# A change to a kernel

A Trainium2 kernel in Tile for eight cores. Each change is traced through the code before it is run; then its result is given, and at the end why.

## The inputs

From the reference program:

~~~python
D_MODEL = 1024
BATCH = 1
SEQ = 256
DEPTH = 2
DIFF_QK_DIM = 64
DIFF_V_DIM = 2 * DIFF_QK_DIM
N_DIFF_HEADS = (D_MODEL // 2) // DIFF_V_DIM
DIFF_WIDTH = N_DIFF_HEADS * DIFF_V_DIM
SG_GROUP_DIM = 128
N_SG_GROUPS = (D_MODEL // 2) // SG_GROUP_DIM
SG_WIDTH = N_SG_GROUPS * SG_GROUP_DIM
MIX_WIDTH = DIFF_WIDTH + SG_WIDTH
CHUNK = 128
QK_COLS = N_DIFF_HEADS * 2 * DIFF_QK_DIM
IN_COLS = 2 * QK_COLS + DIFF_WIDTH + 2 * SG_WIDTH
ROPE_THETA = 10000.0
Q_BLOCK = 128
N_EXPERT_GROUPS = 4
EXPERTS_PER_GROUP = 8
N_EXPERTS = N_EXPERT_GROUPS * EXPERTS_PER_GROUP
TOP_K_IN_GROUP = 2
D_EXPERT = 512
DEEPNORM_ALPHA = (2.0 * DEPTH) ** 0.25
DEEPNORM_BETA = (8.0 * DEPTH) ** -0.25
LN_EPS = 1e-5
ADA_SCALE = 0.1
kernel_name = "hymba_diffattn_sgmlp_hmoe_deepnorm"
~~~

The reference program's inputs, by name, type and shape, before any split over the cores:

~~~text
x: bfloat16 [1, 256, 1024]
c: bfloat16 [1, 1024]
w_ada: bfloat16 [2, 1024, 6144]
b_ada: bfloat16 [2, 6144]
w_in: bfloat16 [2, 1024, 2560]
lambda_q1: bfloat16 [2, 64]
lambda_k1: bfloat16 [2, 64]
lambda_q2: bfloat16 [2, 64]
lambda_k2: bfloat16 [2, 64]
subln_g: bfloat16 [2, 128]
sg_ln_g: bfloat16 [2, 4, 128]
sg_ln_b: bfloat16 [2, 4, 128]
w_spatial: bfloat16 [2, 4, 128, 128]
b_spatial: bfloat16 [2, 4, 128]
w_out: bfloat16 [2, 1024, 1024]
ln1_g: bfloat16 [2, 1024]
ln1_b: bfloat16 [2, 1024]
w_group: bfloat16 [2, 1024, 4]
b_group: bfloat16 [2, 4]
w_router: bfloat16 [2, 4, 1024, 8]
b_router: bfloat16 [2, 4, 8]
w_gate: bfloat16 [2, 32, 1024, 512]
w_up: bfloat16 [2, 32, 1024, 512]
w_down: bfloat16 [2, 32, 512, 1024]
ln2_g: bfloat16 [2, 1024]
ln2_b: bfloat16 [2, 1024]
~~~

## The kernel

This version passes the check below. Parts that the changes do not touch are left out, as marked.

~~~python
import math
import numpy as np
import ml_dtypes
import concourse.bass as bass
import concourse.tile as tile
from concourse import mybir
BF = mybir.dt.bfloat16
F32 = mybir.dt.float32
ALU = mybir.AluOpType
ACTF = mybir.ActivationFunctionType
AX = mybir.AxisListType
G8 = [list(range(8))]
ALPHA = math.sqrt(2.0)
EPS = 1e-5
C = 64
DEPTH = 2
NEG = -1e30
_ALL = ("core_a", "core_b", "hbm")
_GRP = ("core_a", "core_b")
def input_shard_spec():
    return {
        "w_ada": (None, None, _ALL),
# ... lines 23 to 34 left out
def _tables():
    inv = 1.0 / (10000.0 ** (np.arange(0, 64, 2, dtype=np.float32) / 64))
    ang = np.arange(256, dtype=np.float32)[:, None] * inv[None, :]
    cos, sin = np.cos(ang).astype(np.float32), np.sin(ang).astype(np.float32)
    rope = np.zeros((2, 128, 193), np.float32)
    for h in range(2):
        for j, hh in enumerate((h, 0, 1)):
            rope[h, :, j * 64:j * 64 + 32] = cos[hh * 128:(hh + 1) * 128]
            rope[h, :, j * 64 + 32:j * 64 + 64] = sin[hh * 128:(hh + 1) * 128]
        rope[h, :, 192] = h * 128
    return rope.reshape(2 * 128, 193)
def kernel(tc, ins, outs):
# ... lines 47 to 52 left out
    def depend(late, early):
        tc.add_manual_dep(late.ins, early.ins.name,
                          mybir.DependencyInfo(mybir.DependencyClass.Sync, mybir.DependencyReason.DATA),
                          reason="weight stream order")
    def order(late, early):
        tc.add_manual_dep(late.ins, early.ins.name,
                          mybir.DependencyInfo(mybir.DependencyClass.NoSync, mybir.DependencyReason.DATA),
                          reason="issue order")
# ... lines 61 to 65 left out
    ):
        def bank(dt=F32, name="bank"):
            return pp.tile([128, 512 if dt == F32 else 1024], dt, name=name, tag="bank")
        issued = []
        gate_inst = [None]
        def stream(dst, src_):
            d = nc.sync.dma_start(out=dst, in_=src_)
            if len(issued) >= 6:
                depend(d, issued[-4])
            if gate_inst[0] is not None:
                depend(d, gate_inst[0])
            issued.append(d)
            return d
        pending = []
        def pump(n, gate=None):
            gate_inst[0] = gate
            for _ in range(min(n, len(pending))):
                pending.pop(0)()
            gate_inst[0] = None
        ada = [[None, None], [None, None]]
# ... lines 86 to 88 left out
        def plan_ada(l):
            src_ = ins["w_ada"][l].rearrange("(k p) n -> p k n", p=128)
            for i in range(2):
                for j in range(2):
                    def go(i=i, j=j):
                        if j == 0:
                            ada[l][i] = wp.tile([128, 4, 768], BF, name=f"ada{l}{i}", tag="ada", bufs=2)
                        stream(ada[l][i][:, 2 * j:2 * j + 2], src_[:, 4 * i + 2 * j:4 * i + 2 * j + 2, :])
                    pending.append(go)
        def plan_win(l):
            src_ = ins["w_in"][l].rearrange("(k p) (j g c) -> p k j g c", p=128, j=5, g=4)
            for i in range(2):
                for k in range(4):
                    def go(i=i, k=k):
                        if k == 0:
                            win[l][i] = wp.tile([128, 4, 5, 128], BF, name=f"win{l}{i}", tag="win", bufs=2)
                        stream(win[l][i][:, k],
                               src_[:, 4 * i + k, :, bass.ds(grp, 1), :].rearrange("p j g c -> p j (g c)"))
                    pending.append(go)
        def plan_wout(l):
            def go():
                wout[l] = cp.tile([128, 8, 128], BF, name=f"wout{l}")
                stream(wout[l][:], ins["w_out"][l].rearrange("(k p) n -> p k n", p=128))
            pending.append(go)
        wall = wp.tile([128, 12, 4096], BF, name="wall")
        NAMES = ("w_gate", "w_up", "w_down")
        def plan_expert(l, e, names=("w_gate", "w_up", "w_down")):
            for nm in names:
                kk = 8 if nm != "w_down" else 4
                n_ = 512 if nm != "w_down" else 1024
                src_ = ins[nm][l, e].rearrange("(k p) n -> p k n", p=128)
                s = kk // 4
                for j in range(4):
                    def go(nm=nm, j=j, s=s, src_=src_, kk=kk, n_=n_):
                        experts[l, e, nm] = wall[:, e * 3 + NAMES.index(nm)].rearrange("p (k n) -> p k n", n=n_)
                        stream(experts[l, e, nm][:, s * j:s * j + s], src_[:, s * j:s * j + s, :])
                    pending.append(go)
        def plan_pair(l, p):
            for e in (2 * p, 2 * p + 1):
                plan_expert(l, e, ("w_gate", "w_up"))
            for e in (2 * p, 2 * p + 1):
                plan_expert(l, e, ("w_down",))
# ... lines 131 to 133 left out
        crow = cp.tile([20, 128], BF, name="crow")
        small(out=crow[0:8, :], in_=ins["c"][0, :].rearrange("(k p) -> k p", p=128))
        small(out=crow[8:20, :], in_=ins["b_ada"].rearrange("l (k p) -> (l k) p", p=128))
        xt = sp.tile([128, 2, 1024], BF, name="xt", tag="big", bufs=4)
        for h in range(2):
            stream(xt[:, h], ins["x"][0, h * 128:(h + 1) * 128, :])
        dif = cp.tile([128, 256], BF, name="dif")
        nc.gpsimd.iota(dif[:], [[1, 256]], base=0, channel_multiplier=-1, allow_small_or_imprecise_dtypes=True)
        cb = cp.tile([128, 512], BF, name="cb")
        ident, strict, iota, causal = (cb[:, i * 128:(i + 1) * 128] for i in range(4))
        nc.gpsimd.iota(iota, [[1, 128]], base=0, channel_multiplier=0, allow_small_or_imprecise_dtypes=True)
        for dst, op in ((ident, ALU.is_equal), (strict, ALU.is_gt), (causal, ALU.is_ge)):
            nc.vector.tensor_scalar(dst, dif[:, 0:128], 0.0, None, op)
        ccol = cp.tile([128, 8], BF, name="ccol")
        rows = cp.tile([72, 128], BF, name="rows")
        mini = nc.gpsimd.dma_start
        for i, nm in enumerate(("ln1_g", "ln1_b", "ln2_g", "ln2_b")):
            mini(out=rows[i * 16:(i + 1) * 16, :], in_=ins[nm].rearrange("l (k p) -> (l k) p", p=128))
# ... lines 152 to 155 left out
        lamt = cp.tile([2, 4, 64], BF, name="lamt")
# ... lines 157 to 165 left out
        ones = cp.tile([128, 128], BF, name="ones")
        nc.vector.memset(ones[:], 1.0)
        inv = cp.tile([128, 1], BF, name="inv")
        nc.vector.memset(inv[:], 1.0 / 1024)
        thr = cp.tile([1, 3, 4], F32, name="thr")
        for i in range(3):
            nc.vector.memset(thr[:, i], float(C * (i + 1)))
        rkey = cp.tile([1, 12], F32, name="rkey")
        nc.vector.tensor_scalar(rkey[:], iota[0:1, 0:12], -1.0, 100.0, ALU.mult, ALU.add)
        mhalf = cp.tile([128, 2], F32, name="mhalf")
        nc.vector.memset(mhalf[:], -0.5)
        cps = bank(BF, "cps")
        nc.tensor.transpose(cps[:, 0:20], crow[:], ident[0:20, 0:20])
        nc.scalar.activation(ccol[:], cps[:, 0:8], ACTF.Silu)
        bada = cp.tile([128, 12], F32, name="bada")
        nc.vector.tensor_copy(bada[:], cps[:, 8:20])
        cols = cp.tile([128, 72], F32, name="cols")
        def lncol(i, l):
            return cols[:, i * 16 + l * 8:i * 16 + l * 8 + 8]
        def allgather(dst, src, stream):
            with tc.collective(replica_groups=G8, shared_outs=[dst], sems=1, stream=stream) as cc:
                (s,) = cc.sems
                inc = cc.remote_dma_broadcast_einops(dst, src, remote_sem=s, repeat="R p f -> S p R f")
                cc.wait_inc(s, inc, acquire=[dst])
        def alltoall(dst, src, stream):
            with tc.collective(replica_groups=G8, shared_outs=[dst], sems=1, stream=stream) as cc:
                (s,) = cc.sems
                inc = cc.remote_dma_broadcast_einops(dst, src, remote_sem=s, rearrange="R p S f -> S p R f")
                cc.wait_inc(s, inc, acquire=[dst])
        def keep_warm(n, name, cols=512):
            ps = bank(F32, f"warm_{name}")
            for i in range(n):
                nc.tensor.matmul(ps[:, 0:cols], ident, cb[:, 0:cols], start=True, stop=True)
        mods = []
        own6 = []
        def modulation(l, behind=None):
            hv = []
            for i in range(2):
                mp = bank(F32, f"modp{l}{i}")
                for j in range(6):
                    for k in range(4):
                        mm = nc.tensor.matmul(mp[:, j:j + 1], ada[l][i][:, k, j * 128:(j + 1) * 128],
                                              ccol[:, 4 * i + k:4 * i + k + 1], start=(k == 0), stop=(k == 3))
                        if behind is not None:
                            order(mm, behind)
                hv.append(mp)
            mine = cp.tile([128, 6], F32, name=f"modm{l}")
            nc.vector.tensor_tensor(mine[:], hv[0][:, 0:6], bada[:, 6 * l:6 * l + 6], ALU.add)
            m = nc.vector.tensor_tensor(mine[:], mine[:], hv[1][:, 0:6], ALU.add)
            mall = cp.tile([128, 8, 6], F32, name=f"moda{l}")
            allgather(mall[:], mine[:], "mod")
            mods.append(mall[:].rearrange("p r j -> p (r j)"))
            return m
        def own_mod(l, behind=None):
            o6 = cp.tile([128, 6], F32, name=f"own6{l}")
            d = nc.vector.tensor_scalar(o6[:].unsqueeze(2),
                                        mods[l].rearrange("p (b k) -> p b k", k=8)[:, :, bass.ds(pid, 1)],
                                        1.0, None, ALU.add)
            if behind is not None:
                order(d, behind)
            own6.append(o6)
        def affine(l, sh, sc, ln, lnl, name, behind=None):
            A = sp.tile([128, 8], F32, name=f"A_{name}", tag=f"A_{name}")
            B = sp.tile([128, 8], F32, name=f"B_{name}", tag=f"B_{name}")
            scm = mods[l][:, sc * 8:sc * 8 + 8]
            shm = mods[l][:, sh * 8:sh * 8 + 8]
            d = nc.vector.tensor_scalar(A[:], scm, 1.0, None, ALU.add)
            if behind is not None:
                order(d, behind)
            if ln is None:
                return A, shm
            nc.vector.tensor_tensor(B[:], A[:], lncol(ln + 1, lnl), ALU.mult)
            nc.vector.tensor_tensor(B[:], B[:], shm, ALU.add)
            nc.vector.tensor_tensor(A[:], A[:], lncol(ln, lnl), ALU.mult)
            return A, B
        xT = sp.tile([128, 8, 256], BF, name="xT", tag="big", bufs=4)
        m0 = modulation(0)
        for kk in range(2):
            ps = bank(BF, f"xtp{kk}")
            for k4 in range(4):
# ... lines 246 to 253 left out
        ropeh = cp.tile([128, 193], F32, name="rope")
# ... lines 255 to 258 left out
        def late(out, in_):
            depend(nc.gpsimd.dma_start(out=out, in_=in_), last_win)
        rps = bank(BF, "rps")
        nc.tensor.transpose(rps[:, 0:72], rows[:], ident[0:72, 0:72])
        nc.vector.tensor_copy(cols[:], rps[:, 0:72])
        sgl = cp.tile([128, 2, 2, 128], BF, name="sgl")
        sgp = bank(F32, "sgp")
        for i in range(4):
            nc.tensor.matmul(sgp[:, i * 128:(i + 1) * 128], ident[0:72, 68 + i:69 + i].to_broadcast([72, 128]), rows[:],
                             start=True, stop=True)
        nc.scalar.copy(sgl[:].rearrange("p i l d -> p (i l d)"), sgp[:])
        wsp = cp.tile([128, 2, 128], BF, name="wsp")
        late(out=wsp[:], in_=ins["w_spatial"].rearrange("l g t s -> t (l g) s"))
        rt = cp.tile([128, 2, 36], BF, name="rt")
# ... lines 273 to 276 left out
        rbias = cp.tile([1, 2, 36], BF, name="rbias")
        late(out=rbias[:, :, 0:4], in_=ins["b_group"].rearrange("(o l) e -> o l e", o=1))
        late(out=rbias[:, :, 4:36], in_=ins["b_router"].rearrange("(o l) g e -> o l (g e)", o=1))
        oln = cp.tile([128, 8], F32, name="oln")
# ... lines 281 to 283 left out
        axT = sp.tile([128, 256], F32, name="axT0", tag="axTa")
        nc.vector.tensor_scalar(axT[:].unsqueeze(1), xT[:, bass.ds(pid, 1), :], ALPHA, None, ALU.mult)
        rta = cp.tile([128, 8, 72], BF, name="rta")
        def fold_rows(A, B, wk, n, name, sc=1.0 / 1024):
            AB = sp.tile([128, 8, 2], BF, name=f"AB_{name}", tag=f"AB_{name}")
            nc.vector.tensor_scalar(AB[:, :, 0], A[:], sc, None, ALU.mult)
            nc.vector.tensor_copy(AB[:, :, 1], B[:])
            rsb = sp.tile([2, n], F32 if n < 64 else BF, name=f"rsb_{name}", tag=f"rsb_{name}")
# ... lines 292 to 300 left out
            hi = sp.tile([2, n], BF, name=f"hi_{name}", tag=f"hi_{name}")
            nc.vector.tensor_copy(hi[:], rsb[:])
            return hi, rsb
        sel2 = cp.tile([2, 2, 128], BF, name="sel2")
        for i in range(2):
            nc.vector.tensor_copy(sel2[:, i], ident[0:2, i:i + 1].to_broadcast([2, 128]))
        def fold_router(l):
# ... lines 308 to 310 left out
            lo = sp.tile([2, 36], BF, name=f"rlo{l}", tag="rlo")
            nc.vector.tensor_tensor(lo[:], rsb[:], hi[:], ALU.subtract)
            mb = sp.tile([128, 36], F32, name=f"rmb{l}", tag="rmb")
            bb = sp.tile([128, 36], F32, name=f"rbb{l}", tag="rbb")
# ... lines 315 to 322 left out
            ra = sp.tile([128, 8, 36], F32, name=f"ra{l}", tag="ra")
            nc.vector.tensor_tensor(ra[:], r_, A2[:].unsqueeze(2).to_broadcast([128, 8, 36]), ALU.mult)
            rw = sp.tile([128, 8, 36], BF, name=f"rw{l}", tag="rw")
            nc.vector.tensor_tensor(rw[:], ra[:], mb[:].unsqueeze(1).to_broadcast([128, 8, 36]), ALU.subtract)
            return A2, B2, rw, bb
        def fold_win(l, A, B, behind):
            def wk(k):
                return win[l][k // 4][:, k % 4].rearrange("p j c -> p (j c)")
            AB = sp.tile([128, 8, 2], BF, name="AB_w", tag="AB_w")
            order(nc.vector.tensor_scalar(AB[:, :, 0], A[:], -1.0, None, ALU.mult), behind[0])
            order(nc.vector.tensor_copy(AB[:, :, 1], B[:]), behind[0])
            sc = [wp.tile([128, 4, 768], BF, name=f"wsc{i}", tag="ada", bufs=2) for i in range(2)]
            res = []
            for k in range(8):
                dst = sc[k // 4][:, k % 4, 0:640]
                if k % 3 == 2:
                    order(nc.scalar.activation(dst, wk(k), ACTF.Copy, scale=A[:, k:k + 1]), behind[2])
                else:
                    order(nc.vector.tensor_scalar(dst, wk(k), A[:, k:k + 1], None, ALU.mult), behind[0])
                res.append(dst)
            rw_ = sp.tile([2, 640], BF, name="fwr", tag="fwr")
            ps = [bank(F32, f"fw{i}") for i in range(2)]
            for k in range(8):
                for i in range(2):
                    nc.tensor.matmul(ps[i][0:2, 0:320], AB[:, k], wk(k)[:, i * 320:(i + 1) * 320],
                                     start=(k == 0), stop=(k == 7))
            order(nc.scalar.copy(rw_[:, 0:320], ps[0][0:2, 0:320]), behind[2])
            order(nc.vector.tensor_copy(rw_[:, 320:640], ps[1][0:2, 0:320]), behind[0])
            return res, rw_
        def share_y(pw, gate, ax, name, token_major=False):
            yb = sp.tile([128, 256], BF, name=f"yb_{name}", tag="yb")
            y_op = nc.vector.scalar_tensor_tensor(yb[:], pw, gate, ax, ALU.mult, ALU.add)
            if token_major:
# ... lines 356 to 358 left out
                yt = sp.tile([128, 256], BF, name=f"yt_{name}", tag="yt")
                nc.vector.tensor_copy(yt[:], tp[:, 0:256])
            else:
                yt = yb
            yall = sp.tile([128, 8, 256], BF, name=f"yall_{name}", tag=f"yall{name[-1]}")
            sta = sp.tile([128, 8, 4], F32, name=f"sta_{name}", tag=f"sta{name[-1]}")
            sq = sp.tile([128, 256], BF, name=f"sq_{name}", tag="sq")
            sq_op = nc.scalar.activation(sq[:], yb[:], ACTF.Square)
            ps = bank(F32, f"st_{name}")
            for i, t in enumerate((yb, sq)):
                for h in range(2):
                    nc.tensor.matmul(ps[:, i * 2 + h:i * 2 + h + 1], t[:, h * 128:(h + 1) * 128], inv[:],
                                     start=True, stop=True)
            st = sp.tile([128, 4], F32, name=f"sst_{name}", tag="sst")
# ... lines 373 to 379 left out
            s4 = sp.tile([128, 4], F32, name=f"s4_{name}", tag="s4", bufs=2)
            nc.vector.tensor_reduce(s4[:], sta[:].rearrange("p r c -> p c r"), AX.X, ALU.add)
            var = sp.tile([128, 2], F32, name=f"var_{name}", tag="var", bufs=2)
            nc.vector.tensor_tensor(var[:], s4[:, 0:2], s4[:, 0:2], ALU.mult)
            nc.vector.tensor_tensor(var[:], s4[:, 2:4], var[:], ALU.subtract)
            nc.vector.tensor_scalar(var[:], var[:], 0.0, EPS, ALU.max, ALU.add)
            rstd = sp.tile([128, 2], F32, name=f"rstd_{name}", tag="rstd", bufs=2)
            nc.gpsimd.tensor_tensor(rstd[:], var[:], mhalf[:], ALU.pow)
            return yall, s4, rstd, var, (g1, y_op, sq_op), yb
        def normalize(yall, s4, rstd, name):
            n = sp.tile([128, 2, 1024], BF, name=f"n_{name}", tag="big", bufs=4)
            nmr = sp.tile([128, 2], F32, name=f"nmr_{name}", tag="nmr")
            nc.vector.scalar_tensor_tensor(nmr[:], s4[:, 0:2], -1.0, rstd[:], ALU.mult, ALU.mult)
            for h in range(2):
                ps = bank(BF, f"ntp_{name}{h}")
                for k in range(8):
                    nc.tensor.transpose(ps[:, k * 128:(k + 1) * 128], yall[:, k, h * 128:(h + 1) * 128], ident)
                nc.scalar.activation(n[:, h], ps[:], ACTF.Identity, bias=nmr[:, h:h + 1], scale=rstd[:, h:h + 1])
            return n
        def residual(n, ln, l, name):
            ps = bank(BF, f"rtp_{name}")
            for h in range(2):
                nc.tensor.transpose(ps[:, h * 128:(h + 1) * 128], n[h], ident)
            ax = sp.tile([128, 256], F32, name=f"axT_{name}", tag=f"axT{name[-1]}")
            nc.vector.tensor_scalar(ax[:], ps[:, 0:256], oln[:, ln * 2 + l:ln * 2 + l + 1],
                                    oln[:, (ln + 1) * 2 + l:(ln + 1) * 2 + l + 1], ALU.mult, ALU.add)
            return ax
        def overflow(l, tbl, rk, comb, n1, A2, B2, part):
            why = "the table is made of in-range indices above"
            nov = nc.values_load(tbl[:, 8:9], min_val=0, max_val=8, skip_runtime_bounds_check_because=why)
            with tc.If(nov > 0):
                with tc.For_i(0, nov, 1) as it:
# ... lines 412 to 414 left out
                    rkc = sp.tile([128, 2, 3, 4], F32, name=f"rkc{l}", tag="rkc")
                    for c in range(3):
                        nc.vector.tensor_scalar(rkc[:, :, c], rk[:], -float(C * (c + 1)), None, ALU.add)
                    ro = sp.tile([128, 2, 2], F32, name=f"ro{l}", tag="ro")
# ... lines 419 to 421 left out
                    so = sp.tile([128, 2, 2, C], BF, name=f"so{l}", tag="so")
# ... lines 423 to 430 left out
                    xo = sp.tile([128, 8, C], BF, name=f"xo{l}", tag="xo")
# ... lines 432 to 440 left out
                    sg = sp.tile([C, 512], F32, name=f"osg{l}", tag="osg")
                    nc.scalar.activation(sg[:], gu[0][0:C, :], ACTF.Silu)
                    hb = sp.tile([C, 512], BF, name=f"ohb{l}", tag="ohb")
# ... lines 444 to 447 left out
                    ho = sp.tile([128, 4, C], BF, name=f"oh{l}", tag="hh", bufs=4)
                    nc.vector.tensor_copy(ho[:].rearrange("p j s -> p (j s)"), ph[:, 0:4 * C])
                    ys = sp.tile([C, 1024], BF, name=f"oys{l}", tag="ysb", bufs=2)
# ... lines 451 to 460 left out
                    pto = sp.tile([C, 256], BF, name=f"opto{l}", tag="yt")
# ... lines 462 to 471 left out
        hT = sp.tile([128, 8, 256], BF, name="hT0", tag="big", bufs=4)
# ... lines 473 to 478 left out
        rstd1 = None
        lprod = sp.tile([2, 2, 64], F32, name="lprod", tag="rt1")
        for i in range(2):
            order(nc.vector.tensor_tensor(lprod[:, i], lamt[:, 2 * i], lamt[:, 2 * i + 1], ALU.mult), last_h[0])
        lsum = cp.tile([2, 3], F32, name="lsum")
        nc.vector.tensor_reduce(lsum[:, 0:2], lprod[:], AX.X, ALU.add)
        lexp = cp.tile([2, 2], F32, name="lexp")
        order(nc.scalar.activation(lexp[:], lsum[:, 0:2], ACTF.Exp), last_h[1])
        ldia = cp.tile([2, 2], F32, name="ldia")
        nc.vector.tensor_tensor(lsum[:, 2:3], lexp[:, 1:2], lexp[:, 0:1], ALU.subtract)
        nc.vector.tensor_scalar(ldia[:], ident[0:2, 0:2], lsum[:, 2:3], None, ALU.mult)
        ones2 = cp.tile([2, 128], F32, name="ones2")
        nc.vector.memset(ones2[:], 1.0)
        mask = cp.tile([128, 256], BF, name="mask")
        order(nc.vector.tensor_scalar(mask[:], dif[:], ropeh[:, 192:193], NEG, ALU.is_gt, ALU.mult), last_h[0])
        def lambdas(last_proj):
            lps = bank(F32, "lps")
            order(nc.tensor.matmul(lps[:, 0:2], ones2[:], ldia[:], start=True, stop=True), last_proj)
            nlam = cp.tile([128, 2], F32, name="nlam")
            subc = cp.tile([128, 2], F32, name="subc")
            wps = bank(BF, "wps")
            for ll in range(2):
                order(nc.tensor.transpose(wps[:, ll * 128:(ll + 1) * 128], wsp[:, ll, :], ident), last_proj)
            wspT = cp.tile([128, 2, 128], BF, name="wspT")
            def rest(behind):
                for ll in range(2):
                    li = 0.8 - 0.6 * math.exp(-0.3 * ll)
                    order(nc.vector.tensor_scalar(nlam[:, ll:ll + 1], lps[:, ll:ll + 1], -li, None, ALU.add), behind)
                    order(nc.vector.tensor_scalar(subc[:, ll:ll + 1], cols[:, 64 + ll:65 + ll], 1.0 - li, None, ALU.mult),
                          behind)
                for ll in range(2):
                    order(nc.vector.tensor_tensor(wspT[:, ll], wps[:, ll * 128:(ll + 1) * 128], causal, ALU.mult), behind)
            return nlam, subc, wspT, rest
        with tc.collective(replica_groups=G8, shared_outs=[rta[:]], sems=1, stream="mod") as cc:
            (rs,) = cc.sems
# ... lines 514 to 516 left out
        for l in range(DEPTH):
            px = bank(F32, f"px{l}")
            py = bank(F32, f"py{l}")
            def wcol(k, a, b):
                return (win[l][k // 4][:, k % 4].rearrange("p j c -> p (j c)") if l == 0 else wsc[k])[:, a * 128:b * 128]
            if l == 1:
                ms = sp.tile([128, 2, 2], BF, name="ms", tag="ms")
                nc.vector.tensor_copy(ms[:, :, 0], s41[:, 0:2])
                nc.vector.tensor_tensor(ms[:, :, 1], var1[:], rstd1[:], ALU.mult)
                r3 = sp.tile([128, 3], F32, name="r3", tag="r3")
                nc.vector.tensor_copy(r3[:, 0:1], rstd1[:, bass.ds(half, 1)])
                nc.vector.tensor_copy(r3[:, 1:3], rstd1[:])
            groups = ((px[:, 0:128], 0, 1, 2, "s"), (px[:, 128:256], 1, 2, 0, ""), (px[:, 256:384], 1, 2, 1, "e"),
                      (py[:, 256:512], 3, 5, 2, "s"), (py[:, 0:128], 2, 3, 0, ""), (py[:, 128:256], 2, 3, 1, "e"))
            def proj(gs):
                for k in range(8):
                    for (dst, a, b, own, f) in gs:
                        lhs = hT[:, k, bass.ds(half * 128, 128) if own == 2 else slice(own * 128, (own + 1) * 128)]
                        mm = nc.tensor.matmul(dst, lhs, wcol(k, a, b), start=(k == 0 and f == "s"),
                                              stop=(k == 7 and l == 0 and f == "e"))
                return mm
            if l == 0:
                nlam, subc, wspT, wsp_rest = lambdas(proj(groups))
            else:
                proj(groups[:3])
                proj(groups[3:])
                msp = bank(BF, "msp")
                for h in range(2):
                    nc.tensor.transpose(msp[0:2, h * 128:(h + 1) * 128], ms[:, h], ident)
                msT = sp.tile([2, 256], BF, name="msT", tag="msT")
                nc.vector.tensor_copy(msT[:], msp[0:2, 0:256])
                for (dst, a, b, own, f) in groups:
                    lhs = msT[:, bass.ds(half * 128, 128) if own == 2 else slice(own * 128, (own + 1) * 128)]
                    nc.tensor.matmul(dst, lhs, whi[:, a * 128:b * 128], start=False, stop=f == "e")
            if l == 0:
                rp = rope
            else:
                rp = sp.tile([128, 3, 2, 32], F32, name="ropes", tag="ropes")
                nc.vector.tensor_tensor(rp[:].rearrange("p a b c -> p a (b c)"),
                                        rope.rearrange("p a b c -> p a (b c)"),
                                        r3[:].unsqueeze(2).to_broadcast([128, 3, 64]), ALU.mult)
            pv = px[:, 0:384].rearrange("p (a m h d) -> p a m h d", a=3, m=2, h=2)
            qk = sp.tile([128, 3, 2, 2, 32], BF, name=f"qk{l}", tag="qk")
            t1 = sp.tile([128, 3, 2, 2, 32], F32, name=f"rt1{l}", tag="rt1")
            t2 = sp.tile([128, 3, 2, 2, 32], F32, name=f"rt2{l}", tag="rt2")
            cosb = rp[:, :, 0, :].unsqueeze(2).to_broadcast([128, 3, 2, 32])
            sinb = rp[:, :, 1, :].unsqueeze(2).to_broadcast([128, 3, 2, 32])
            for hh in range(2):
                nc.vector.tensor_tensor(t1[:, :, :, hh], pv[:, :, :, hh], cosb, ALU.mult)
# ... lines 566 to 571 left out
            qkT = sp.tile([128, 384], BF, name=f"qkT{l}", tag="qkT")
# ... lines 573 to 575 left out
            zz = sp.tile([128, 2, 128], F32, name=f"zz{l}", tag="zz")
            vb = sp.tile([128, 2, 128], BF, name=f"vb{l}", tag="vb")
# ... lines 578 to 584 left out
            nmax = sp.tile([128, 2], F32, name=f"nmax{l}", tag="nmax")
            ssum = sp.tile([128, 2], F32, name=f"ssum{l}", tag="ssum")
            pe = sp.tile([128, 2, 256], BF, name=f"pe{l}", tag="pe")
            dm = sp.tile([128, 2, 128], BF, name=f"dm{l}", tag="dm")
            rsum = sp.tile([128, 2], F32, name=f"rsum{l}", tag="rsum")
# ... lines 590 to 603 left out
            if l == 1:
                tp = bank(BF, "otp")
                ot = sp.tile([128, 256], BF, name="ot", tag="yt")
# ... lines 607 to 617 left out
            aT = sp.tile([128, 2, 128], BF, name=f"aT{l}", tag="aT")
# ... lines 619 to 622 left out
            sqo = sp.tile([128, 128], F32, name=f"sqo{l}", tag="sqo")
            ssq = sp.tile([128, 1], F32, name=f"ssq{l}", tag="ssq")
# ... lines 625 to 627 left out
            on = sp.tile([128, 2, 128], BF, name=f"on{l}", tag="on")
            nc.vector.tensor_scalar(on[:, 0], po[:, 0:128], ssq[:], None, ALU.mult)
            zst = sp.tile([128, 6], F32, name=f"zst{l}", tag="zst")
            zmv = sp.tile([128, 2], F32, name=f"zmv{l}", tag="zmv")
            nc.vector.bn_stats(zst[:], zz[:, 1])
            nc.vector.bn_aggr(zmv[:], zst[:])
            zr = sp.tile([128, 1], F32, name=f"zr{l}", tag="zr")
            nc.vector.tensor_scalar(zr[:], zmv[:, 1:2], EPS, None, ALU.add)
            nc.gpsimd.tensor_tensor(zr[:], zr[:], mhalf[:, 0:1], ALU.pow)
            zn = sp.tile([128, 128], F32, name=f"zn{l}", tag="zn")
            nc.vector.tensor_scalar(zn[:], zz[:, 1], zmv[:, 0:1], zr[:], ALU.subtract, ALU.mult)
            nc.gpsimd.tensor_tensor(zn[:], zn[:], sgl[:, 0, l], ALU.mult)
            znb = sp.tile([128, 128], BF, name=f"znb{l}", tag="znb")
# ... lines 641 to 648 left out
            mx = sp.tile([128, 2, 128], BF, name=f"mx{l}", tag="mx")
            nc.scalar.copy(mx[:, 1], to[:, 128:256])
            gm = nc.vector.tensor_scalar(mx[:, 0], to[:, 0:128], subc[:, l:l + 1], None, ALU.mult)
            mxa = sp.tile([128, 8, 2, 128], BF, name=f"mxa{l}", tag="mxa")
            allgather(mxa[:].rearrange("p r h d -> p r (h d)"), mx[:].rearrange("p h d -> p (h d)"), "mix")
            pump(4, gm)
            A2, B2, rw, rbb = fold_router(l)
            keep_warm(5, f"o{l}")
            pw = bank(F32, f"pw{l}")
            for i in range(8):
                ty, g = i // 4, i % 4
                nc.tensor.matmul(pw[:, 0:256], wout[l][:, i, :], mxa[:, 2 * g:2 * g + 2, ty, :],
                                 start=(i == 0), stop=(i == 7))
            yall, s4, rstd, _, g1, _ = share_y(pw[:, 0:256], own6[l][:, 2:3], axT[:], f"{l}a")
            pump(1000, g1[0])
            keep_warm(7, f"y{l}")
            pr = bank(F32, f"pr{l}")
            for h in range(2):
# ... lines 667 to 669 left out
            lg = sp.tile([128, 2, 36], F32, name=f"lg{l}", tag="lg")
            for h in range(2):
                nc.vector.scalar_tensor_tensor(lg[:, h], pr[:, h * 36:(h + 1) * 36], rstd[:, h:h + 1], rbb[:],
                                               ALU.mult, ALU.add)
            n1 = normalize(yall, s4, rstd, f"{l}a")
            gmax = sp.tile([128, 2], F32, name=f"gmax{l}", tag="gmax")
            nc.vector.tensor_reduce(gmax[:], lg[:, :, 0:4], AX.X, ALU.max)
            gmb = gmax[:].unsqueeze(2).to_broadcast([128, 2, 4])
            noth = sp.tile([128, 2, 4], F32, name=f"noth{l}", tag="noth")
            nc.vector.tensor_tensor(noth[:], lg[:, :, 0:4], gmb, ALU.is_lt)
            em = sp.tile([128, 2, 4, 8], F32, name=f"em{l}", tag="em")
            v8 = sp.tile([128, 2, 8], F32, name=f"v8{l}", tag="v8")
            for h in range(2):
                nc.vector.scalar_tensor_tensor(em[:, h], noth[:, h].unsqueeze(2).to_broadcast([128, 4, 8]), NEG,
                                               lg[:, h, 4:36].rearrange("p (g e) -> p g e", g=4), ALU.mult, ALU.add)
            for h in range(2):
                nc.vector.max(v8[:, h], em[:, h].rearrange("p g e -> p (g e)"))
            own = em[:].rearrange("p h g e -> p h (g e)")[:, :, bass.ds(pid * 4, 4)]
            v1b = v8[:, :, 1:2].to_broadcast([128, 2, 4])
            sel = sp.tile([128, 2, 4], BF, name=f"sel{l}", tag="sel")
            nc.vector.tensor_tensor(sel[:], own, v1b, ALU.is_ge)
            nsel = sp.tile([128, 2, 4], F32, name=f"nsel{l}", tag="nsel")
# ... lines 692 to 696 left out
            rk = sp.tile([128, 2, 4], F32, name=f"rk{l}", tag="rk")
            nc.vector.tensor_tensor(rk[:].rearrange("p h e -> p (h e)"), nsel[:].rearrange("p h e -> p (h e)"),
                                    pk[:, 0:8], ALU.add)
            pc = bank(F32, f"pc{l}")
            for h in range(2):
                nc.tensor.matmul(pc[:, 0:4], ones[:], sel[:, h], start=(h == 0), stop=(h == 1))
            flag = sp.tile([1, 3, 4], F32, name=f"flag{l}", tag="flag")
            nc.vector.tensor_tensor(flag[:], pc[0:1, 0:4].unsqueeze(1).to_broadcast([1, 3, 4]), thr[:], ALU.is_gt)
            key = sp.tile([1, 12], F32, name=f"key{l}", tag="key")
            nc.vector.tensor_tensor(key[:], flag[:].rearrange("p c e -> p (c e)"), rkey[:], ALU.mult)
            tblf = sp.tile([1, 16], F32, name=f"tblf{l}", tag="tblf")
            nc.vector.max(tblf[:, 0:8], key[:])
            nc.vector.tensor_scalar(tblf[:, 0:8], tblf[:, 0:8], -1.0, 100.0, ALU.mult, ALU.add)
            nc.vector.tensor_reduce(tblf[:, 8:9], flag[:].rearrange("p c e -> p (c e)"), AX.X, ALU.add)
            tbl = sp.tile([1, 16], mybir.dt.int32, name=f"tbl{l}", tag="tbl")
            nc.vector.tensor_copy(tbl[:, 0:9], tblf[:, 0:9])
            S = sp.tile([128, 2, 4, C], BF, name=f"S{l}", tag="S")
            Sw = sp.tile([128, 2, 4, C], BF, name=f"Sw{l}", tag="Sw")
            for h in range(2):
                for e in range(4):
                    nc.vector.tensor_scalar(S[:, h, e], iota[:, 0:C], rk[:, h, e:e + 1], None, ALU.is_equal)
            keep_warm(3, f"s{l}")
            xg = sp.tile([128, 8, 4, C], BF, name=f"xg{l}", tag="big", bufs=4)
            for k in range(8):
                pg = bank(F32, f"pg{l}{k}")
# ... lines 722 to 724 left out
                if k % 2 == 0:
                    nc.vector.tensor_scalar(xg[:, k].rearrange("p e s -> p (e s)"), pg[:, 0:4 * C], A2[:, k:k + 1],
                                            B2[:, k:k + 1], ALU.mult, ALU.add)
                else:
                    nc.scalar.activation(xg[:, k].rearrange("p e s -> p (e s)"), pg[:, 0:4 * C], ACTF.Identity,
                                         bias=B2[:, k:k + 1], scale=A2[:, k:k + 1])
            t10 = sp.tile([128, 2, 9], F32, name=f"t10{l}", tag="t10")
            nc.vector.tensor_tensor(t10[:, :, 0:4], own, v8[:, :, 0:1].to_broadcast([128, 2, 4]), ALU.subtract)
            nc.vector.tensor_tensor(t10[:, :, 4:5], v8[:, :, 1:2], v8[:, :, 0:1], ALU.subtract)
            nc.vector.tensor_tensor(t10[:, :, 5:9], lg[:, :, 0:4], gmb, ALU.subtract)
            e10 = sp.tile([128, 2, 9], F32, name=f"e10{l}", tag="e10")
            nc.scalar.activation(e10[:], t10[:], ACTF.Exp)
            den = sp.tile([128, 2], F32, name=f"den{l}", tag="den")
            nc.vector.tensor_reduce(den[:], e10[:, :, 5:9], AX.X, ALU.add)
            nc.vector.scalar_tensor_tensor(den[:], e10[:, :, 4], 1.0, den[:], ALU.add, ALU.mult)
            nc.vector.reciprocal(den[:], den[:])
            comb = sp.tile([128, 2, 4], F32, name=f"comb{l}", tag="comb")
            nc.vector.tensor_tensor(comb[:], e10[:, :, 0:4], den[:].unsqueeze(2).to_broadcast([128, 2, 4]), ALU.mult)
            for h in range(2):
                for e in range(4):
                    nc.gpsimd.tensor_scalar(Sw[:, h, e], S[:, h, e], comb[:, h, e:e + 1], None, ALU.mult)
            hs = {}
            yps = {}
            def gate_up(e):
                pgu = bank(F32, f"pgu{l}{e}")
# ... lines 750 to 756 left out
                sg = sp.tile([128, 4 * C], F32, name=f"sg{l}{e}", tag="sg", bufs=2)
                nc.scalar.activation(sg[:], pgu[:, 0:256], ACTF.Silu)
                hs[e] = sp.tile([128, 4, C], BF, name=f"hh{l}{e}", tag="hh", bufs=4)
                nc.vector.tensor_tensor(hs[e][:].rearrange("p j s -> p (j s)"), sg[:], pgu[:, 256:512], ALU.mult)
            def down(e):
                p, i = e // 2, e % 2
                if i == 0:
                    yps[p] = [sp.tile([128, 1024], BF, name=f"ysb{l}{p}", tag="ysb", bufs=2),
                              sp.tile([128, 8, 2, C], BF, name=f"yT{l}{p}", tag="yT")]
                pd = bank(F32, f"pd{l}{e}")
                for b in range(8):
                    for j in range(4):
                        nc.tensor.matmul(pd[:, b * C:(b + 1) * C], experts[l, e, "w_down"][:, j, b * 128:(b + 1) * 128],
                                         hs[e][:, j], start=(b == 0 and j == 0), stop=(b == 7 and j == 3))
                pv = pd[:].rearrange("p (b s) -> p b s", b=8)
                nc.vector.tensor_copy(yps[p][1][:, 0:4, i], pv[:, 0:4])
                nc.scalar.copy(yps[p][1][:, 4:8, i], pv[:, 4:8])
            def slots(p):
                ps = bank(BF, f"yt{l}{p}")
                for b in range(8):
                    nc.tensor.transpose(ps[:, b * 128:(b + 1) * 128], yps[p][1][:, b].rearrange("p i s -> p (i s)"),
                                        ident)
                nc.vector.tensor_copy(yps[p][0][:, 0:512], ps[:, 0:512])
                nc.scalar.copy(yps[p][0][:, 512:1024], ps[:, 512:1024])
            gate_up(0)
            gate_up(1)
            down(0)
            PT = sp.tile([128, 2, 2, 128], BF, name=f"PT{l}", tag="PT")
            pt = bank(BF, f"pt{l}")
            for p in range(2):
                for h in range(2):
                    nc.tensor.transpose(pt[:, (p * 2 + h) * 128:(p * 2 + h + 1) * 128],
                                        Sw[:, h, 2 * p:2 * p + 2].rearrange("p e s -> p (e s)"), ident)
            nc.vector.tensor_copy(PT[:].rearrange("p e h t -> p (e h t)"), pt[:, 0:512])
            axT2 = residual([n1[:, h, bass.ds(pid * 128, 128)] for h in range(2)], 0, l, f"{l}m")
# ... lines 792 to 796 left out
            part = sp.tile([128, 8, 256], BF, name=f"part{l}", tag="big", bufs=4)
            acc = [bank(F32, f"acc{l}{b}") for b in range(4)]
            def combine(p, b):
                for i in range(2):
                    blk = 2 * b + i
                    mm = nc.tensor.matmul(acc[b][:, i * 256:(i + 1) * 256], yps[p][0][:, blk * 128:(blk + 1) * 128],
                                          PT[:, p].rearrange("p h t -> p (h t)"), start=(p == 0 and i == 0),
                                          stop=(p == 1 and i == 1))
                return mm
            for b in range(4):
                combine(0, b)
            down(3)
            slots(1)
            for b in range(4):
                last_comb = combine(1, b)
                dst = part[:, 2 * b:2 * b + 2].rearrange("p b t -> p (b t)")
                if b % 2 == 0:
                    nc.vector.tensor_copy(dst, acc[b][:])
                else:
                    nc.scalar.copy(dst, acc[b][:])
            overflow(l, tbl, rk, comb, n1, A2, B2, part)
            if l == 0:
                plan_pair(1, 0)
                plan_pair(1, 1)
                pump(1000)
            if l == 0:
                modulation(1, last_comb)
            recv = sp.tile([128, 8, 256], BF, name=f"recv{l}", tag="recv")
            alltoall(recv[:], part[:], "moe")
            if l == 1:
                lnf = sp.tile([128, 2, 1024], BF, name="lnf", tag="big", bufs=4)
                for i in range(2):
                    for c in range(2):
                        ps = bank(F32, f"lnf{i}{c}")
                        for k in range(4):
                            row = (2 + i) * 16 + 8 + c * 4 + k
                            nc.tensor.matmul(ps[:, k * 128:(k + 1) * 128], ident[0:72, row:row + 1].to_broadcast([72, 128]),
                                             rows[:], start=True, stop=True)
                        (nc.vector.tensor_copy if c else nc.scalar.copy)(lnf[:, i, c * 512:(c + 1) * 512], ps[:])
            else:
                keep_warm(4, f"m{l}")
            pf = bank(F32, f"pf{l}")
            for r in range(8):
                nc.tensor.matmul(pf[:, 0:256], ident, recv[:, r], start=(r == 0), stop=(r == 7))
            yall2, s42, rstd1, var1, g2, yb2 = share_y(pf[:, 0:256], own6[l][:, 5:6], axT2[:], f"{l}b", token_major=(l == 1))
            if l == 0:
                keep_warm(4, "w1")
                A1, B1 = affine(1, 0, 1, 2, 0, "a1", g2[1])
                wsc, whi = fold_win(1, A1, B1, g2)
# ... lines 846 to 848 left out
        ob = sp.tile([128, 2, 1024], BF, name="ob", tag="big", bufs=4)
        nmr = sp.tile([128, 1], F32, name="nmrf", tag="nmr")
        nc.vector.scalar_tensor_tensor(nmr[:], s42[:, 1:2], -1.0, rstd1[:, 1:2], ALU.mult, ALU.mult)
        nc.vector.tensor_scalar(ob[:, 0].rearrange("p (r d) -> p r d", r=8), yall2[:, :, 0:128],
                                s42[:, 0:1], rstd1[:, 0:1], ALU.subtract, ALU.mult)
        nc.scalar.activation(ob[:, 1].rearrange("p (r d) -> p r d", r=8), yall2[:, :, 128:256], ACTF.Identity,
                             bias=nmr[:], scale=rstd1[:, 1:2])
        for h in range(2):
            for c, eng in ((0, nc.vector), (1, nc.vector if h == 0 else nc.gpsimd)):
                cs = slice(c * 512, (c + 1) * 512)
                eng.tensor_tensor(ob[:, h, cs], ob[:, h, cs], lnf[:, 0, cs], ALU.mult)
                eng.tensor_tensor(ob[:, h, cs], ob[:, h, cs], lnf[:, 1, cs], ALU.add)
            (nc.sync if h == 0 else nc.scalar).dma_start(out=out[0, h * 128:(h + 1) * 128, :], in_=ob[:, h])
~~~

## The check

Each version is built for the chip and then run in the instruction-level simulator with its race detector on. The run must end, and the outputs must be finite and agree with the reference within bounds. A version can fail by a data race, a semaphore race, a deadlock, NaN or inf, wrong values, a read of memory that it has not written, or a refusal by the build. The simulator fills memory that was never written with NaN and refuses most reads of bytes that still belong to an earlier tile. Tile gives a tile its slot at its first write; tiles of one tag take their slots in the order in which the code first writes them, while other ready work may be reordered; a deadlock over slots is found when the kernel is built.

## Change 1, to the kernel above

~~~diff
--- before.py
+++ after.py
@@ -198,24 +198,24 @@
                 nc.tensor.matmul(ps[:, 0:cols], ident, cb[:, 0:cols], start=True, stop=True)
         mods = []
         own6 = []
-        def modulation(l, behind=None):
-            hv = []
-            for i in range(2):
-                mp = bank(F32, f"modp{l}{i}")
-                for j in range(6):
-                    for k in range(4):
-                        mm = nc.tensor.matmul(mp[:, j:j + 1], ada[l][i][:, k, j * 128:(j + 1) * 128],
-                                              ccol[:, 4 * i + k:4 * i + k + 1], start=(k == 0), stop=(k == 3))
-                        if behind is not None:
-                            order(mm, behind)
-                hv.append(mp)
-            mine = cp.tile([128, 6], F32, name=f"modm{l}")
-            nc.vector.tensor_tensor(mine[:], hv[0][:, 0:6], bada[:, 6 * l:6 * l + 6], ALU.add)
-            m = nc.vector.tensor_tensor(mine[:], mine[:], hv[1][:, 0:6], ALU.add)
+        def gemv(l, i, behind=None):
+            mp = bank(F32, f"modp{l}{i}")
+            for j in range(6):
+                for k in range(4):
+                    mm = nc.tensor.matmul(mp[:, j:j + 1], ada[l][i][:, k, j * 128:(j + 1) * 128],
+                                          ccol[:, 4 * i + k:4 * i + k + 1], start=(k == 0), stop=(k == 3))
+                    if behind is not None:
+                        order(mm, behind)
+            if i == 0:
+                mine = cp.tile([128, 6], F32, name=f"modm{l}")
+                nc.vector.tensor_tensor(mine[:], mp[:, 0:6], bada[:, 6 * l:6 * l + 6], ALU.add)
+                mods.append(mine)
+                return
+            mine = mods.pop()
+            nc.vector.tensor_tensor(mine[:], mine[:], mp[:, 0:6], ALU.add)
             mall = cp.tile([128, 8, 6], F32, name=f"moda{l}")
             allgather(mall[:], mine[:], "mod")
             mods.append(mall[:].rearrange("p r j -> p (r j)"))
-            return m
         def own_mod(l, behind=None):
             o6 = cp.tile([128, 6], F32, name=f"own6{l}")
             d = nc.vector.tensor_scalar(o6[:].unsqueeze(2),
@@ -239,7 +239,8 @@
             nc.vector.tensor_tensor(A[:], A[:], lncol(ln, lnl), ALU.mult)
             return A, B
         xT = sp.tile([128, 8, 256], BF, name="xT", tag="big", bufs=4)
-        m0 = modulation(0)
+        for i in range(2):
+            gemv(0, i)
         for kk in range(2):
             ps = bank(BF, f"xtp{kk}")
             for k4 in range(4):
@@ -384,7 +385,7 @@
             nc.vector.tensor_tensor(var[:], s4[:, 2:4], var[:], ALU.subtract)
             nc.vector.tensor_scalar(var[:], var[:], 0.0, EPS, ALU.max, ALU.add)
             rstd = sp.tile([128, 2], F32, name=f"rstd_{name}", tag="rstd", bufs=2)
-            nc.gpsimd.tensor_tensor(rstd[:], var[:], mhalf[:], ALU.pow)
+            nc.gpsimd.tensor_scalar(rstd[:], var[:], -0.5, None, ALU.pow)
             return yall, s4, rstd, var, (g1, y_op, sq_op), yb
         def normalize(yall, s4, rstd, name):
             n = sp.tile([128, 2, 1024], BF, name=f"n_{name}", tag="big", bufs=4)
@@ -528,8 +529,8 @@
                 nc.vector.tensor_copy(r3[:, 1:3], rstd1[:])
             groups = ((px[:, 0:128], 0, 1, 2, "s"), (px[:, 128:256], 1, 2, 0, ""), (px[:, 256:384], 1, 2, 1, "e"),
                       (py[:, 256:512], 3, 5, 2, "s"), (py[:, 0:128], 2, 3, 0, ""), (py[:, 128:256], 2, 3, 1, "e"))
-            def proj(gs):
-                for k in range(8):
+            def proj(gs, k0=0, k1=8):
+                for k in range(k0, k1):
                     for (dst, a, b, own, f) in gs:
                         lhs = hT[:, k, bass.ds(half * 128, 128) if own == 2 else slice(own * 128, (own + 1) * 128)]
                         mm = nc.tensor.matmul(dst, lhs, wcol(k, a, b), start=(k == 0 and f == "s"),
@@ -539,10 +540,11 @@
                 nlam, subc, wspT, wsp_rest = lambdas(proj(groups))
             else:
                 proj(groups[:3])
-                proj(groups[3:])
+                proj(groups[3:], 0, 3)
                 msp = bank(BF, "msp")
                 for h in range(2):
                     nc.tensor.transpose(msp[0:2, h * 128:(h + 1) * 128], ms[:, h], ident)
+                proj(groups[3:], 3, 8)
                 msT = sp.tile([2, 256], BF, name="msT", tag="msT")
                 nc.vector.tensor_copy(msT[:], msp[0:2, 0:256])
                 for (dst, a, b, own, f) in groups:
@@ -672,6 +674,7 @@
                 nc.vector.scalar_tensor_tensor(lg[:, h], pr[:, h * 36:(h + 1) * 36], rstd[:, h:h + 1], rbb[:],
                                                ALU.mult, ALU.add)
             n1 = normalize(yall, s4, rstd, f"{l}a")
+            keep_warm(7, f"r{l}")
             gmax = sp.tile([128, 2], F32, name=f"gmax{l}", tag="gmax")
             nc.vector.tensor_reduce(gmax[:], lg[:, :, 0:4], AX.X, ALU.max)
             gmb = gmax[:].unsqueeze(2).to_broadcast([128, 2, 4])
@@ -700,8 +703,16 @@
             pc = bank(F32, f"pc{l}")
             for h in range(2):
                 nc.tensor.matmul(pc[:, 0:4], ones[:], sel[:, h], start=(h == 0), stop=(h == 1))
+            S = sp.tile([128, 2, 4, C], BF, name=f"S{l}", tag="S")
+            Sw = sp.tile([128, 2, 4, C], BF, name=f"Sw{l}", tag="Sw")
+            for h in range(2):
+                for e in range(4):
+                    eng = nc.gpsimd if h == 1 and e >= 2 else nc.vector
+                    sop = eng.tensor_scalar(S[:, h, e], iota[:, 0:C], rk[:, h, e:e + 1], None, ALU.is_equal)
+                    last_S = sop if eng is nc.vector else last_S
             flag = sp.tile([1, 3, 4], F32, name=f"flag{l}", tag="flag")
-            nc.vector.tensor_tensor(flag[:], pc[0:1, 0:4].unsqueeze(1).to_broadcast([1, 3, 4]), thr[:], ALU.is_gt)
+            order(nc.vector.tensor_tensor(flag[:], pc[0:1, 0:4].unsqueeze(1).to_broadcast([1, 3, 4]), thr[:], ALU.is_gt),
+                  last_S)
             key = sp.tile([1, 12], F32, name=f"key{l}", tag="key")
             nc.vector.tensor_tensor(key[:], flag[:].rearrange("p c e -> p (c e)"), rkey[:], ALU.mult)
             tblf = sp.tile([1, 16], F32, name=f"tblf{l}", tag="tblf")
@@ -710,12 +721,7 @@
             nc.vector.tensor_reduce(tblf[:, 8:9], flag[:].rearrange("p c e -> p (c e)"), AX.X, ALU.add)
             tbl = sp.tile([1, 16], mybir.dt.int32, name=f"tbl{l}", tag="tbl")
             nc.vector.tensor_copy(tbl[:, 0:9], tblf[:, 0:9])
-            S = sp.tile([128, 2, 4, C], BF, name=f"S{l}", tag="S")
-            Sw = sp.tile([128, 2, 4, C], BF, name=f"Sw{l}", tag="Sw")
-            for h in range(2):
-                for e in range(4):
-                    nc.vector.tensor_scalar(S[:, h, e], iota[:, 0:C], rk[:, h, e:e + 1], None, ALU.is_equal)
-            keep_warm(3, f"s{l}")
+            keep_warm(5, f"s{l}")
             xg = sp.tile([128, 8, 4, C], BF, name=f"xg{l}", tag="big", bufs=4)
             for k in range(8):
                 pg = bank(F32, f"pg{l}{k}")
@@ -771,10 +777,11 @@
                 pv = pd[:].rearrange("p (b s) -> p b s", b=8)
                 nc.vector.tensor_copy(yps[p][1][:, 0:4, i], pv[:, 0:4])
                 nc.scalar.copy(yps[p][1][:, 4:8, i], pv[:, 4:8])
+            last_slot = [None]
             def slots(p):
                 ps = bank(BF, f"yt{l}{p}")
                 for b in range(8):
-                    nc.tensor.transpose(ps[:, b * 128:(b + 1) * 128], yps[p][1][:, b].rearrange("p i s -> p (i s)"),
+                    last_slot[0] = nc.tensor.transpose(ps[:, b * 128:(b + 1) * 128], yps[p][1][:, b].rearrange("p i s -> p (i s)"),
                                         ident)
                 nc.vector.tensor_copy(yps[p][0][:, 0:512], ps[:, 0:512])
                 nc.scalar.copy(yps[p][0][:, 512:1024], ps[:, 512:1024])
@@ -807,6 +814,8 @@
                 combine(0, b)
             down(3)
             slots(1)
+            if l == 0:
+                gemv(1, 0, last_slot[0])
             for b in range(4):
                 last_comb = combine(1, b)
                 dst = part[:, 2 * b:2 * b + 2].rearrange("p b t -> p (b t)")
@@ -820,7 +829,7 @@
                 plan_pair(1, 1)
                 pump(1000)
             if l == 0:
-                modulation(1, last_comb)
+                gemv(1, 1, last_comb)
             recv = sp.tile([128, 8, 256], BF, name=f"recv{l}", tag="recv")
             alltoall(recv[:], part[:], "moe")
             if l == 1:
@@ -834,7 +843,7 @@
                                              rows[:], start=True, stop=True)
                         (nc.vector.tensor_copy if c else nc.scalar.copy)(lnf[:, i, c * 512:(c + 1) * 512], ps[:])
             else:
-                keep_warm(4, f"m{l}")
+                keep_warm(5, f"m{l}")
             pf = bank(F32, f"pf{l}")
             for r in range(8):
                 nc.tensor.matmul(pf[:, 0:256], ident, recv[:, r], start=(r == 0), stop=(r == 7))
~~~

### Trace

1. The hunks, in order.
 - (a) `modulation` becomes `gemv(l, i, behind)`. It touches the `bank` tag (`modp{l}{i}`), `ada[l][i]`, the `mine` tile in `cp`, the Python list `mods`, and the "mod" allgather. `return m` goes.
 - (b) `m0 = modulation(0)` becomes `gemv(0, 0); gemv(0, 1)`.
 - (c) `rstd` in `share_y` becomes a GpSimd `tensor_scalar` with immediate -0.5 and `ALU.pow`.
 - (d) `proj` takes `k0, k1`. In layer 1 the `py` groups run k 0..2, then the `msp` transposes, then k 3..7.
 - (e) `keep_warm(7, f"r{l}")` is new, one more `bank` tile.
 - (f) `S` and `Sw` move ahead of `flag`. Two of the eight `S` writes go to GpSimd, and `flag` gets an `order` edge on `last_S`. `keep_warm` s goes from 3 to 5.
 - (g) `slots` records `last_slot[0]`.
 - (h) `gemv(1, 0, last_slot[0])` stands before the second combine, `gemv(1, 1, last_comb)` where `modulation(1, ...)` was, and `keep_warm` m goes from 4 to 5.

2. The `mods` list, by hand. `gemv(0,0)` leaves `[modm0]`. `gemv(0,1)` pops `modm0`, adds the second half, gathers, and leaves `[mall0]`. In layer 0 `gemv(1,0)` leaves `[mall0, modm1]`, and `gemv(1,1)` pops `modm1` and leaves `[mall0, mall1]`. Could someone read `mods[1]` while it holds the raw tile? Between the two calls stand `combine(1, b)`, the copies into `part`, `overflow(...)`, `plan_pair` and `pump`. `overflow` receives `tbl, rk, comb, n1, A2, B2, part` and is partly left out, but its layer is 0 there. The printed reader of `mods[1]` is `affine(1, 0, 1, ...)`, after `gemv(1, 1, last_comb)`. The pop takes the last element, which is the intended one.

3. Arithmetic of the halves. `mine = mp0 + bada[:, 6l:6l+6]`, later `mine += mp1`; the old sum was the same. In `mp`, each column j runs k 0..3 with `start=(k == 0)`. The PSUM rules of the Trainium skill say that a start clears bits over the whole bank but not data. Column j-1 is finished when column j starts, so the six sums survive.

4. Does `ada[1][0]` exist, and is it loaded, when `gemv(1,0)` is traced? `ada[l][i]` is bound inside `go`, at pump time. The call to `plan_ada(1)` is in lines left out. `pump(1000, g1[0])` empties `pending` earlier in the same layer, and no printed planning of ada stands between that pump and the new place; the only later printed plans are `plan_pair(1, 0)` and `plan_pair(1, 1)`. A plan in lines 792 to 796 would need a pump of its own. The DMA writes are tracked by the tile, so the matmul waits for data.

5. Can that wait close a cycle? PE runs `gemv(1,0)` ahead of `combine(1,b)`. The loads of `ada[1][0]` need a slot of tag "ada" (2 bufs), released when `gemv(0,0)` is done; they also need `depend(d, issued[-4])` and gates such as `gm` or `g1[0]`, all of which precede the combines of layer 0. Layer 1 expert loads, which overwrite `wall` and wait for layer 0's reads, are planned later and come after on the queue. The next tiles of "ada" are `wsc0` and `wsc1`, first written in `fold_win`, after both gemvs have read. No load of `ada[1][0]` waits on the combine, so the cycle does not form.

6. PSUM slots around the new gemv. First writes in order: `acc0..3`, `pd03`, `yt01`, `modp10`. The four `acc` banks are held until the second combine. `modp10` needs one other bank; `pd03` is freed by the copies into `yps`, `yt01` by the copies out, and neither needs `modp10` or `combine(1,b)`. `modp10` is freed by the DVE add, which needs only `bada`. `modp11` comes after. The pool's `bufs` is left out, but its first-write sequence can always advance.

7. Crossing the `If`. The overflow block now lies between the halves. `modm1` is a `cp` tile written before it and read after it, as `part` also spans it. The edge to `last_slot[0]` joins two PE instructions on the near side of the block, in trace order. `gemv(1,1)` keeps its former edge to `last_comb`. Nothing points backward.

8. `m0` and `return m`. A use of `m0` in the left-out lines 246 to 258 would be a name error; no printed line uses it, so the verdict does not rest on it.

9. Hunk (c). GpSimd reads `var` `[128, 2]` F32 and writes `rstd`, both in SBUF, so the PSUM ban on GpSimd is not touched. `var` was clamped at 0 and had EPS added, so `var ** -0.5` is finite and equals the old result with `mhalf`, which held -0.5. `zr` still reads `mhalf`, so that tile stays used. `normalize` and the `lg` ops read the `rstd` tile of the first `share_y` call of their layer, and `r3` reads `rstd1`, from the second call in layer 0, as before.

10. Hunk (d), layer 1. `px` groups run k 0..7. `py` then runs k=0, whose first matmul has `start` for `py[:, 256:512]` and clears the bank; `py[:, 0:128]` and `128:256` at k=0 find clear bits and overwrite. k 1, 2 add. The two transposes write `msp`, a different bank tile; transposes clear bits only in their own bank, so the open group in `py` is not reset. k 3..7 add with `start` false since `k == 0` fails. The rank-2 matmul with `msT` closes with `stop=f == "e"`. All eight k are covered once. `ms` is read by the transposes a little earlier than before, but its two writes stand above. Layer 0 calls `proj(groups)` with defaults, 0..8.

11. Hunk (e). The bank is written by seven identity matmuls and not read; its slot returns when they finish. `pr` and the `ntp` banks before it are drained by DVE and ACT operations that do not need the warm bank. `cb` was written long before.

12. Hunk (f): who writes the inputs? `rk` is written just above `pc`, `iota` at the start. For h=0, e=0 the engine is vector and `last_S` is bound; for h=1, e=2 and 3 it is GpSimd and `last_S` stays h=1, e=1. Binding needs `eng is nc.vector` to hold on the first trip, which an engine attribute gives. Is the GpSimd form legal? All of `iota`, `rk` and `S` are SBUF, the shape is `[128, 64]`, and the kernel's `Sw` line uses the same instruction with a `[128,1]` F32 scalar on GpSimd; the comparison operator is the new part. Values up to 63 are exact in BF.

13. Two engines write disjoint slices of `S`; PE and the `Sw` line read them. Tile makes the semaphores from tile accesses. The GpSimd read of a GpSimd write keeps to the same partitions, so each core reads what it wrote.

14. The edge `flag` behind `last_S`: both are on VectorE, a strict FIFO queue, and S is traced first. S needs `rk`, from `pk` and `nsel`, not from `flag` or `tbl`. `pc` is held slightly longer, until `flag`; the next bank is the `keep_warm` s one, and S does not need it. For layer 1 the `S` slot waits on layer 0 readers, all earlier. No cycle.

15. Weighing. No step found a certain fault. The riskiest new access is the read of `ada[1][0]` by `gemv(1, 0, last_slot[0])` ahead of the combine, closed by `pump(1000, g1[0])` and by the slot release after `gemv(0,0)`. Residual doubt lies with a use of `m0` in unseen lines and with the GpSimd `is_equal`. The forecast is that the version should pass.

Verdict before the run: it passes the check (chance of passing: 87 in 100).

### Result

The version was refused by the build.

~~~text
AssertionError: tensor_scalar on nc.gpsimd: op0=pow and op1=bypass must each be one of bypass, add, subtract, mult, max, min, is_equal, is_gt, is_ge, is_le, is_lt, the Pool engine's TENSOR_SCALAR op set (neuron-cc: NCC_IXCG966 "Instruction engine check failed (Pool)"; a bit-vector op pair is a Vector-engine-only form there, NCC_IBIR766). not_equal and the bit-vector ops run on nc.vector.tensor_scalar; divide, pow, mod and abs_max on neither engine's tensor_scalar
~~~

## Trying a fix

The build refuses a `tensor_scalar` on `nc.gpsimd` because its op0 is pow and its op1 is bypass; the Pool op set in the message holds bypass but not pow, and it adds that pow runs on neither engine's `tensor_scalar`. The line is the one in `share_y` that hunk (c) rewrote: `nc.gpsimd.tensor_scalar(rstd[:], var[:], -0.5, None, ALU.pow)`. Step 9 checked memory and arithmetic there, not the operator. A repair has to raise `var` to -0.5 by a form the build accepts. The former `nc.gpsimd.tensor_tensor` with `mhalf` does so: `mhalf` is [128, 2] F32, as `var` is, and holds -0.5. Moving the line to `nc.vector` would not help: by the message, pow runs on neither engine's `tensor_scalar`. `zr` already uses `tensor_tensor`. The added GpSimd `is_equal` and the `Sw` line's mult are both in the listed set, so no other printed line repeats the slip.

~~~diff
--- before.py
+++ after.py
@@ -386,5 +386,5 @@
             nc.vector.tensor_scalar(var[:], var[:], 0.0, EPS, ALU.max, ALU.add)
             rstd = sp.tile([128, 2], F32, name=f"rstd_{name}", tag="rstd", bufs=2)
-            nc.gpsimd.tensor_scalar(rstd[:], var[:], -0.5, None, ALU.pow)
+            nc.gpsimd.tensor_tensor(rstd[:], var[:], mhalf[:], ALU.pow)
             return yall, s4, rstd, var, (g1, y_op, sq_op), yb
         def normalize(yall, s4, rstd, name):
~~~

The restored line is the instruction that passed before the change, with equal shapes and the same result, so the refusal should go. It brings no new tile or wait. The refusal came while the kernel was being built, so it may have hidden a later fault: the split modulation around the overflow block, the GpSimd writes of `S`, or the interleaved `msp` transposes. The trace found none of these at fault, and a pass is expected. Chance of passing: 88 in 100.

The patched version passed the check.

The run confirms that the refused instruction was the only obstacle to a pass in this check; the patched version was not run on a chip. The patch cures the fault for the check. It gives up one part of the change, the immediate exponent in `rstd`, so `share_y` reads `mhalf` again. The other hunks stay and passed together; none was tested alone.

## Why change 1 failed

The deciding rule comes from the build's message: the set of ALU ops that GpSimd accepts belongs to the instruction form, so an op that builds in `tensor_tensor` need not build in `tensor_scalar`. The assertion concerns the instruction's ops, so no data or timing enters. Before the change, `rstd` and `zr` both took their power through `tensor_tensor` with the exponent in a tile, which kept these lines clear of the rule.

On a chip. The build refuses this version, so no program exists and nothing reaches a chip.

The trace in hindsight. Step 9 went wrong. It asked whether GpSimd may reach the operands and whether the value is finite and equal to the old one, and closed there. It left open whether an ALU op legal in `tensor_tensor` is legal in `tensor_scalar`. The printed code gave a hint: both printed `pow` uses in the passing kernel, `rstd` and `zr`, are `tensor_tensor` with the exponent tile `mhalf`, memset to -0.5, where an immediate would look simpler. No printed `tensor_scalar` there uses `pow`. That is a hint, not the list itself, which the message prints.

Step 12 did notice a new op on GpSimd, `is_equal`, and step 15 kept it as a doubt; the message lists it as allowed, and the patched version keeps it. Step 15 ranked the read of `ada[1][0]` as riskiest, while the changed form of the `rstd` instruction was not named. Step 9's arithmetic, that the two forms give the same value, is right but did not decide the case.

To carry over. When a change puts an ALU op into a `tensor_scalar`, check the op against the op set of that instruction on that engine, even where `tensor_tensor` takes the op. `pow` is refused in `tensor_scalar` on GpSimd and, by the message, on VectorE too, and a tile holding a constant exponent such as `mhalf` is a sign of it.
